# A change to a kernel

A Trainium2 kernel in raw Bass. Each change is traced through the code before it is run; then its result is given, and at the end why.

## The inputs

From the reference program:

~~~python
D_MODEL = 1024
BATCH = 1
SEQ = 512
DEPTH = 1
MEM_LEN = 256
MIX_WIDTH = D_MODEL
GDN_HEADS = 4
GDN_HEAD_DIM = 128
GDN_WIDTH = GDN_HEADS * GDN_HEAD_DIM
CFM_WIDTH = MIX_WIDTH - GDN_WIDTH
GDN_SHORT_CONV = 4
CHUNK = 64
CFM_KERNEL = 31
XATTN_HEADS = 4
XATTN_HEAD_DIM = D_MODEL // XATTN_HEADS
D_FF = 2816
FFN_CONV = 3
EPS = 1e-6
IN_COLS = 4 * GDN_WIDTH + 2 * GDN_HEADS + 2 * CFM_WIDTH
DEPTH_2 = 2
N_A_LAYERS = DEPTH_2 // 2
N_B_LAYERS = DEPTH_2 - N_A_LAYERS
RET_HEADS = 4
RET_QK_DIM = 256
RET_V_DIM = 512
RET_WIDTH = RET_HEADS * RET_V_DIM
RET_QK_WIDTH = RET_HEADS * RET_QK_DIM
RET_CHUNK = 128
ROPE_BASE = 10000.0
SB_HEADS = 8
SB_QK_DIM = 128
SB_V_DIM = 256
SB_QK_WIDTH = SB_HEADS * SB_QK_DIM
SB_WIDTH = SB_HEADS * SB_V_DIM
SB_BLOCK = 128
_drawn_inputs = setup_inputs
def setup_inputs(seed=0):
    out = dict(first_inputs(seed))
    for name, value in second_inputs(seed + 1).items():
        if name != "x":
            out[name + "_2"] = value
    return out
def setup_inputs(seed=0):
    import zlib
    import numpy as np
    out = dict(_drawn_inputs(seed))
    spreads = {}
    factors = {'cfm_ln_b': 3.114,
     'ffn_conv_b': 2.749,
     'ret_norm_post_2': 5.823,
     'kv_norm_2': 6.609,
     'sb_norm_pre_2': 6.175,
     'sb_norm_post_2': 6.991}
    for name, (base, spread) in spreads.items():
        noise = np.random.default_rng([zlib.crc32(name.encode()), seed]).standard_normal(out[name].shape)
        drawn = base * np.exp(spread * noise) if base else spread * noise
        out[name] = __import__('jax').numpy.asarray(drawn.astype(out[name].dtype))
    for name, factor in factors.items():
        out[name] = (out[name] * factor).astype(out[name].dtype)
    return out
~~~

## The kernel

This version passes the check below. Parts that the changes do not touch are left out, as marked.

~~~python
from contextlib import ExitStack
import numpy as np
import concourse.bass as bass
from concourse import mybir
F32 = mybir.dt.float32
F32R = mybir.dt.float32r
ALU = mybir.AluOpType
ACT = mybir.ActivationFunctionType
AXX = mybir.AxisListType.X
T = 512
NB = 4
EPS = 1e-6
# ... lines 13 to 38 left out
    def wait_ge(self, sem, value):
        if self.had.get(sem.name, 0) < value:
            self.had[sem.name] = value
            self.e.wait_ge(sem, value)
# ... lines 43 to 45 left out
    def wait_ge(self, *a, **k):
        return self
    def then_inc(self, *a, **k):
        return self
# ... lines 50 to 52 left out
class Halves:
    def __init__(self, first, last):
        self.both = first, last
# ... lines 56 to 111 left out
def program(nc, A, out):
    root = ExitStack()
    with root:
        def sem(n):
            return root.enter_context(nc.semaphore(n))
        def alloc(stack, name, shape, dt=F32):
            return stack.enter_context(nc.sbuf_tensor(name, shape, dt))
# ... lines 119 to 121 left out
        PS = [root.enter_context(nc.psum_tensor(f"ps{i}", [128, 512], F32)) for i in range(8)]
        RAW = [alloc(root, f"raw{i}", [128, SLAB]) for i in range(NRAW)]
        SH = [alloc(root, f"sh{i}", [128, SLAB], F32R) for i in range(NSPL)]
        SL = [alloc(root, f"sl{i}", [128, SLAB], F32R) for i in range(NSPL)]
# ... lines 126 to 131 left out
        ONE = alloc(root, "one", [128, 128])
        RB = alloc(root, "rb", [128, T])
        RC = alloc(root, "rc", [128, 16])
# ... lines 135 to 137 left out
        SPLIT = under("split", [128, 1280], F32R)
# ... lines 139 to 159 left out
            CA = [alloc(ph, f"ca{i}", [128, T]) for i in range(2)]
            VF = alloc(ph, "vf", [128, T])
            SS = alloc(ph, "ss", [128, 2, 128])
            SMV = alloc(ph, "smv", [128, 160])
            WAB = UW[0][:, 0:64]
            WABH = alloc(ph, "wabh", [128, 64], F32R)
            WABL = alloc(ph, "wabl", [128, 64], F32R)
            LNC = alloc(ph, "lnc", [128, 16])
            EG = [alloc(ph, f"eg{i}", [128, 2, 8]) for i in range(2)]
            MSUM = alloc(ph, "msum", [128, 256])
            Q2 = [alloc(ph, f"q2{i}", [128, 2, T]) for i in range(2)]
            EPQ = alloc(ph, "epq", [128, 1])
        X2H = Halves(alloc(root, "x2hd", [128, 4, T], F32R), X2HU)
        X2L = Halves(alloc(root, "x2ld", [128, 4, T], F32R), X2LU)
        H = alloc(root, "h", [128, 8, T])
        Y = alloc(root, "y", [128, 8, T])
        YR = RB
        with ExitStack() as ph:
            QX = [alloc(ph, f"qx{i}", [128, 2, T]) for i in range(2)]
            PM = [alloc(ph, f"pm{i}", [128, NB, 256]) for i in range(2)]
            PT = alloc(ph, "pt", [128, 2, T])
            SX = alloc(ph, "sx", [128, 16])
        with ExitStack() as ph:
            UP = [alloc(ph, f"up{i}", [128, T + 4]) for i in range(4)]
            UC = [alloc(ph, f"uc{i}", [128, T]) for i in range(4)]
        with ExitStack() as ph:
            CS = alloc(ph, "cs", [128, 2, T])
            DD = alloc(ph, "dd", [128, T])
            TM = [alloc(ph, f"tm{i}", [128, T]) for i in range(3)]
            SCL = under("scl", [128, 1280], F32R)
            SC = alloc(ph, "sc", [128, 1280])
            VL = alloc(ph, "vl", [128, NB, T], F32R)
            KQH = alloc(ph, "kqh", [128, 4, T], F32R)
            BN = alloc(ph, "bn", [128, NB, 10])
            SQB = TM + [alloc(ph, "sqb", [128, T])]
        with ExitStack() as ph:
            MH = alloc(ph, "mh", [128, 4, T], F32R)
            ML = alloc(ph, "ml", [128, 4, T], F32R)
            VLS = alloc(ph, "vls", [128, NB, T], F32R)
            ZZS, ZLS = [], []
            for i in range(2):
                ZLS.append(under(f"zl{i}", [128, 1280], F32R))
                ZZS.append(alloc(ph, f"zz{i}", [128, 1280]))
# ... lines 203 to 209 stand in the diff
        MRB = CM[:].rearrange("p a b -> p (a b)")
        QKS = (QK0, QK1)
        MXH = X2HU[:].rearrange("p k (a t) -> p (k a) t", a=2)
        MXL = X2LU[:].rearrange("p k (a t) -> p (k a) t", a=2)
        ABT = VF[0:8, :]
        G16 = DG[0:16, 0:128]
        MSQR = [CP[:, 3, 32 + 256 * i:288 + 256 * i] for i in range(2)]
        SOFF = [0, 512, 896, 1152]
        LONG = slice(0, SOFF[3])
        QR, KR = KQ[:, 0:2, :], KQ[:, 2:4, :]
        QRH, KRH, QRL, KRL = KQH[:, 0:2, :], KQH[:, 2:4, :], KQL[:, 0:2, :], KQL[:, 2:4, :]
        KS, QS = KQ[:, 0:2, :], KQ[:, 2:4, :]
        GR = ACC
        GS = ACC
        TRI, BLK = CM[:, 0, :], CM[:, 1, :]
        csh = {n: CH[:, i, :] for i, n in enumerate(CSH)}
        ab = SMV[:, 0:32].rearrange("p (b c) -> p b c", c=8)
        def sv(i, n=16):
            return SMV[:, 32 + i * 16:32 + i * 16 + n]
        def sv3(i):
            return sv(i).rearrange("p (b h) -> p b h", h=4)
        def prm(n, i=0):
            return PRM[:, PCOL[n] + i:PCOL[n] + i + 1]
        FIRST = [(0, 0), (0, 1), (1, 0), (1, 1), (0, 2), (1, 2), (0, 3), (1, 3), *((2, k) for k in range(4)),
                 *((i, k) for k in range(4, 8) for i in range(3))]
        def xsq(k):
            return XW[k // 2][:, k % 2 * T:k % 2 * T + T]
        def xt(k):
            return (QK0, ACC)[k // 4][:, k % 4, :]
        def mt(k):
            return GT[:, k // 2, (k % 2) * 256:(k % 2) * 256 + 256]
        def hd(x, h):
            return x[:, h * T:h * T + T]
        def h3(x, h):
            return hd(x, h).rearrange("p (b c) -> p b c", c=128)
        def g3(x):
            return x.rearrange("p (g c) -> p g c", c=64)
        def v4(x):
            return x[:].rearrange("p (h b c) -> p h b c", h=2, b=NB)
        RR = (slice(0, 64), slice(64, 128))
        CHUNKS = [(h, tb, par) for h in range(2) for tb in range(NB) for par in range(2)]
        R1, R2, R3, R4 = ([XW[i][:], UW[i][:]] for i in range(4))
# ... lines 252 to 292 left out
        stv, sta, stm = sig("stick_vec"), sig("stick_act"), sig("stick_ps")
        signals = [d_prm, d_prs, xsum, d_cst, d_wab, d_mem, d_cm, d_ch, d_cs, d_dd, d_sb, *d_x, *d_h, *d_w, hi, lo, used, xh, xl,
                   x2h, x2l, sq, sa, cs, ms, pw, dg, rw, rb, hs, zero, hvp, yr, cv, cva, wabh, wabl, lgt, lgp, dcv, dca, vtp, vts,
                   gmm, gdv, gac, ggp, memh, meml, memq, mems, glv, gla, tpd, tpa, tpp, kmv, vma, gtv, gta, lnv, lna, lnp,
                   lnq, onv, onp, onq, ya, yv, hv, axm, axv, axa, ffv, ffa, rtv, rta, rtm, rtg, stv, sta, stm]
        order = weight_order()
        at = {key: j for j, key in enumerate(order)}
# ... lines 300 to 347 left out
        def tensor_program(e):
# ... lines 349 to 351 left out
            def bank(i):
                for s, key in rel[i]:
                    pe.wait_ge(*s[key])
                return PS[i]
# ... lines 356 to 361 left out
            def one(dst, a, b, start, stop):
                return e.matmul(dst, a, b, start=start, stop=stop, skip_group_check=True)
# ... lines 364 to 383 left out
            def group(j0, moving, banks, nk=8, mt=1, ks=None, pre=None, post=None, lag=(0, 0, 1)):
                dst = [[PS[i] for i in b] for b in banks]
                ks = ks or range(nk)
                for r in range(nk + max(lag[:len(moving)])):
                    if r < nk and pre:
                        pre(ks[r])
                    now = [(i, r - lag[i], *m) for i, m in enumerate(moving) if 0 <= r - lag[i] < nk]
# ... lines 391 to 434 left out
            def h_sum(b, k, hf, first):
# ... lines 436 to 444 left out
                for tb in range(2):
                    t = one(PS[4][:, 2 * hf + tb:2 * hf + tb + 1], hsq(k)[:, tb * 128:tb * 128 + 128], ONE[:, 0:1],
                            first and tb == 0, k == (h_heads(b)[-1] if hf else 6 if H_PAIR[b] else 7))
                t.then_inc(*cs(("h", b, k, hf)))
            def h_row(b):
                pe.wait_ge(*dg[("h", b)])
                one(bank(HRB[b])[:], ONE[:], DG[:], True, True).then_inc(*rw(("h", b)))
# ... lines 452 to 469 left out
            one(PS[7][:], ONE[:], xsq(0), True, True).then_inc(*cs("x"))
# ... lines 471 to 648 left out
            def mem():
# ... lines 650 to 653 left out
                for tb in range(2):
                    t = one(b[:, tb:tb + 1], MSUM[:, tb * 128:tb * 128 + 128], ONE[:, 0:1], tb == 0, True)
# ... lines 656 to 660 left out
                one(bank(3)[:, 0:256], ONE[:], DG[:, 0:256], True, True).then_inc(*rw("mem"))
# ... lines 662 to 687 left out
            def cfm_norm():
# ... lines 689 to 694 left out
                one(b[:], ONE[:], CT, True, True).then_inc(*lnp("mean"))
# ... lines 696 to 700 left out
                one(b[:], ONE[:], CSQ[0][:], True, True).then_inc(*lnp("var"))
                rel[5] = [(lna, "ln")]
                yield
            def gdn_out(p):
                yield
                yield
                for h in range(2):
                    b = bank(ONB[p][h])
                    pe.wait_ge(*onv[(p, "sq", h)])
                    one(b[:], ONE[:], SQ[h][:], True, True).then_inc(*onp((p, h)))
# ... lines 711 to 714 left out
            for i, (kind, n) in enumerate(KEYS_GATES):
# ... lines 716 to 733 left out
            def y_sums(b, hf):
# ... lines 735 to 737 left out
                one(t7, ONE[:], SA[:, c], True, False)
                for k in range(apart, 8):
                    pe.wait_ge(*sq[("y", b, k, hf)])
                    t = one(t7, ONE[:], half(SQ, k % 4), False, k == 7)
# ... lines 742 to 759 left out
            def boundary(b, j0, moving):
# ... lines 761 to 770 left out
                for hf in range(2):
                    c = TH[hf]
                    for r in range(9):
# ... lines 774 to 777 left out
                        now = [(i, r - i // 2, *m) for i, m in enumerate(moving) if 0 <= r - i // 2 < 8]
# ... lines 779 to 814 left out
            def attend(h):
# ... lines 816 to 818 left out
                for u in range(2):
                    B = 4 + u
                    b = bank(B)
# ... lines 822 to 828 left out
                    rel[B] = [(axa, ("e", h, 2 * u + 1))]
# ... lines 830 to 832 left out
                for mb in range(2):
                    B = 4 + mb
                    b = bank(B)
# ... lines 836 to 839 left out
                    rel[B] = [(axa, ("pt", h, mb))]
                yield
                for et in range(2):
                    B = 4 + et
                    b = bank(B)
# ... lines 845 to 850 left out
                    rel[B] = [(x2l, ("2o", 2 * h + et))]
# ... lines 852 to 869 left out
            for part, (a0, b0) in enumerate(FFN):
# ... lines 871 to 890 left out
            def retain(h):
                for s in range(NB):
                    n = (4 - s) * 128
                    B = 4 + s % 2
                    b = bank(B)
# ... lines 896 to 901 left out
                    rel[B] = [(rtv, ("sc", h, s))]
                    yield
                for tb in range(NB):
                    B = 6 + tb % 2
                    b = bank(B)
                    pe.wait_ge(*rtv[("sl", h, 3)])
                    for s in range(tb + 1):
                        pe.wait_ge(*rtv[("v", h, s)])
                        c = slice(SOFF[s] + (tb - s) * 128, SOFF[s] + (tb - s) * 128 + 128)
                        t = three(b[:], SPLIT[:, c], SCL[:, c], VH[:, s, :], VL[:, s, :], s == 0, s == tb)
                    t.then_inc(*rtm(("o", h, tb)))
                    rel[B] = [(rtv, ("n", h, tb))]
# ... lines 914 to 918 left out
                for et in range(4):
                    B = 4 + et % 2
                    b = bank(B)
# ... lines 922 to 925 left out
                    rel[B] = [(x2l, (f"2r{h // 2}", (h % 2) * 4 + et))]
# ... lines 927 to 929 left out
            for h in range(4):
                if h == 0:
                    boundary(3, j, [(X, "b3")] * 3)
                for i in range(4):
                    if h:
                        slab(j + i, X, "b3", at_bank=[i])
                    rel[i] = [(rtv, ("tm", h, i))]
                bg.drain()
                tokens(j + 4, X, "b3", RVB[h])
                for tb in range(NB):
                    rel[RVB[h][tb]] = [(rtv, ("v", h, tb))]
                bg.add(retain(h))
                tokens(j + 8, X, "b3", (0, 1, 2, 3))
                for tb in range(NB):
                    rel[tb] = [(rta, ("g", h, tb))]
                gated[h] = True
                j += 12
                if h % 2:
                    src = f"2r{h // 2}"
                    group(j, [(X2, src)] * 3, [[0], [1], [2]], pre=lambda k: bg.drain() if k == 4 else None)
                    for m in range(8 if h == 1 else 4):
                        if m >= 3:
                            slab(j + m, X2, src, at_bank=[m % 4])
                        rel[m % 4] = [(yv, ("y4", 1, m)) if h == 3 else (ya, ("y4", m))]
                    if h == 3:
                        last_four(4, j, X2, src)
                    j += 8
            flow = {"z": 0, "hold": False, "g": set(), "v": set()}
            def weights(p, h):
                ZZ = ZZS[h]
                if p + h == 0:
                    yield
                for s in range(NB):
                    n = (4 - s) * 128
                    B = 4 + s % 2
                    b = bank(B)
                    pe.wait_ge(*stv[("q", p, 1)])
                    t = one(b[:, 0:n], KS[:, h, s * 128:s * 128 + 128], QS[:, h, s * 128:T], True, True)
                    t.then_inc(*stm(("z", p, h, s)))
                    rel[B] = [(stv, ("z", p, h, s))] + ([(sta, ("z", p, h, s))] if n > 128 else [])
                    if s % 2:
                        yield
# ... lines 972 to 993 stand in the diff
                    while flow["hold"] or (p, 2 * h + et) not in flow["g"] or p not in flow["v"]:
                        yield
                    B = 6 + et
                    b = bank(B)
                    for s in range(NB):
                        n = (4 - s) * 128
                        pe.wait_ge(*stv[("wl", p, h, s // 2)])
                        pe.wait_ge(*stv[("v", p, s)])
                        c = slice(h * 256 + et * 128, h * 256 + et * 128 + 128)
                        w = slice(SOFF[s], SOFF[s] + n)
                        t = three(b[:, T - n:T], VH[:, s, c], VLS[:, s, c], ZH[:, w], ZL[:, w], s == 0, s == 3)
                    t.then_inc(*stm(("o", p, h, et)))
                    rel[B] = [(stv, ("o", p, h, et))]
                    yield
            M2 = (MH, ML)
            def sout(p):
                src = f"2s{p}"
                if p == 3:
                    group(j, [(M2, src)] * 2, [[0, 1], [2, 3]], nk=4, mt=2, pre=lambda k: bg.drain() if k == 2 else None)
                for n in range(4 if p < 3 else 2):
                    bb = [2 * (n % 2), 2 * (n % 2) + 1]
                    if p < 3:
                        slab(j + n, M2, src, nk=4, mt=2, at_bank=bb)
                    for m in range(2):
                        rel[bb[m]] = [(yv, ("y5", p, 2 * n + m)) if p else (ya, ("y5", 2 * n + m))]
                if p == 3:
                    last_four(5, j, M2, src, 4, 2)
            for p in range(4):
                if p == 0:
                    boundary(4, j, [(X, "b4"), (X, "b4"), (X2, "2b4")])
                for i in range(4):
                    if p:
                        slab(j + i, X if i < 2 else X2, "b4" if i < 2 else "2b4", at_bank=[i])
                    while flow["z"] < 2 * p:
                        bg.tick()
                    rel[i] = [(stv, ("k" if i < 2 else "q", p, i % 2))]
                bg.drain()
                for part in (weights, values):
                    for h in range(2):
                        bg.add(part(p, h))
                j += 4
                if p:
# ... lines 1036 to 1039 left out
                for part in ("gv" if p == 3 else "vg"):
                    if part == "v":
                        tokens(j, X, "b4", SVB[p])
                        for tb in range(NB):
                            rel[SVB[p][tb]] = [(stv, ("v", p, tb))]
                        flow["v"].add(p)
                    else:
                        for kk in range(4):
                            slab(j + kk, X2, "2b4", at_bank=[kk])
                            rel[kk] = [(stv, ("g", p, kk))]
# ... lines 1050 to 1055 left out
        def scalar_program(e):
# ... lines 1057 to 1065 left out
            def ahead(n):
                while st["hi"] < min(n, NS):
# ... lines 1068 to 1071 left out
                    e.activation(SH[j % NSPL][:], RAW[j % NRAW][:], ACT.Copy).then_inc(*hi(j))
# ... lines 1073 to 1089 left out
            def y_rstd(b, hf):
# ... lines 1091 to 1094 left out
                e.activation(YR[:, TH[hf]], PS[7][:, TH[hf]], ACT.Ln, scale=1.0 / 1024, bias=EPB[:]).then_inc(
                    *yr((b, hf, "ln")))
                ac.wait_ge(*yr[(b, hf, "ln")])
                e.activation(YR[:, TH[hf]], YR[:, TH[hf]], ACT.Exp, scale=-0.5).then_inc(*yr((b, hf)))
# ... lines 1099 to 1103 left out
            def tile_hi(b, k, hf, g, dst, s, key, free):
                ac.wait_ge(*hv[(b, k, hf)])
                ac.wait_ge(*free)
                e.activation(dst[:, k, TH[hf]], H[:, k, TH[hf]], ACT.Copy, scale=prm(g[0], g[1] + k)).then_inc(
# ... lines 1108 to 1110 left out
            for k in range(8):
                ac.wait_ge(*d_x[k][k])
                e.activation(XH[:, k, :], xt(k), ACT.Copy, scale=prm("norm_g", k)).then_inc(*xh(("x", k)))
# ... lines 1114 to 1117 left out
            e.activation(WABH[:], WAB, ACT.Copy).then_inc(*wabh(0))
            ac.wait_ge(*zero["eps"])
            ac.wait_ge(*cs["x"])
            e.activation(RB[:], PS[7][:], ACT.Ln, scale=1.0 / 1024, bias=EPB[:]).then_inc(*yr(("x", "ln")))
            ac.wait_ge(*yr[("x", "ln")])
            e.activation(RB[:], RB[:], ACT.Exp, scale=-0.5).then_inc(*yr("x"))
# ... lines 1124 to 1149 left out
            def relu_exp(p):
                ac.wait_ge(*dcv[("diff", p, 1)])
                e.activation(UA[p], UA[p], ACT.Relu, scale=-1.0).then_inc(*dca(("relu", p)))
                ac.wait_ge(*dca[("relu", p)])
                e.activation(UA[p], UA[p], ACT.Exp, scale=-1.0).then_inc(*dca(("dec", p)))
            def chain(p):
                QK = QKS[p]
                yield
                for h in range(2):
                    ac.wait_ge(*cva[2 * p + h])
                    e.activation(Q2[p][:, h, :], QK[:, h, :], ACT.Square, scale=QSCALE).then_inc(*gac((p, "sq", h)))
# ... lines 1161 to 1164 left out
                e.activation(UT[p], PS[KBANK[p][0]][:], ACT.Copy).then_inc(*gac((p, "tl", 0)))
                yield
                for n_ in range(5):
                    yield
                    if n_ < 4:
                        ac.wait_ge(*gmm[(p, "tx", n_)])
                        e.activation(UT[p], PS[KBANK[p][0]][:], ACT.Copy).then_inc(*gac((p, "tl", n_ + 1)))
                    yield
                yield
                for h in range(2):
                    ac.wait_ge(*gmm[(p, "u", h)])
                    e.activation(hd(R3[p], h), PS[KBANK[p][h]][:], ACT.Copy).then_inc(*gac((p, "u", h)))
                yield
                for par in range(2):
                    ac.wait_ge(*gmm[(p, "w", par)])
                    dst = R1[p].rearrange("p (g q c) -> p g q c", q=2, c=64)[:, :, par, :]
                    e.activation(dst, g3(PS[KBANK[p][par]][:]), ACT.Copy).then_inc(*gac((p, "w", par)))
# ... lines 1182 to 1184 left out
                for h in range(2):
                    ac.wait_ge(*gmm[(p, "o", 7)])
                    e.activation(QK[:, h, :], PS[6 + h][:], ACT.Copy).then_inc(*gac((p, "ot", h)))
            def mem():
                for k in range(8):
                    ac.wait_ge(*d_mem["mem"])
                    e.activation(MXH[:, k, :], mt(k), ACT.Copy, scale=prm("mem_g", k)).then_inc(*memh(("m", k)))
# ... lines 1192 to 1198 left out
            def taps_gp(c):
                for j in range(31):
# ... lines 1201 to 1203 left out
                    if j == 0:
                        e.activation(ACC[:, c, :], src, ACT.Identity, scale=w, bias=prm("cb", c)).then_inc(*tpa((c, 0)))
                    else:
# ... lines 1207 to 1212 left out
                        gpb[("tmp", c, j)], gpb["last"] = tmps[j % 2], (c, j)
                        e.activation(tmps[j % 2], src, ACT.Copy, scale=w).then_inc(*tpa((c, j)))
# ... lines 1215 to 1225 left out
            e.activation(sv(0), sv(0), ACT.Exp, scale=-1.0).then_inc(*dca("exp"))
            ac.wait_ge(*dca["exp"])
            e.activation(sv(0), sv(0), ACT.Ln, bias=1.0).then_inc(*dca("ln"))
            e.activation(sv3(2), ab[:, :, 4:8], ACT.Exp, scale=-1.0).then_inc(*dca("beta"))
# ... lines 1230 to 1257 left out
            gpb["switch"] = gpb["last"]
# ... lines 1259 to 1261 left out
            def cfm_norm():
# ... lines 1263 to 1274 left out
                e.activation(CRS, PS[5][:], ACT.Ln, scale=1.0 / 512, bias=EPB[:]).then_inc(*lna("ln"))
                ac.wait_ge(*lna["ln"])
                e.activation(CRS, CRS, ACT.Exp, scale=-0.5).then_inc(*lna("rs"))
                yield
            def cfm_tail(c):
                ac.wait_ge(*lnv[("sc", c)])
                e.activation(ACC[:, c, :], ACC[:, c, :], ACT.Silu, bias=prm("lb", c)).then_inc(*lna(c))
                ac.wait_ge(*lna[c])
                ac.wait_ge(*used[39])
                e.activation(X2H[:, 4 + c, :], ACC[:, c, :], ACT.Copy).then_inc(*x2h(("2mix", 4 + c)))
            def gdn_out(p):
# ... lines 1286 to 1294 left out
                for h in range(2):
                    ac.wait_ge(*onp[(p, h)])
                    ac.wait_ge(*(onv[(0, "nrm", h)] if p else rw["mem"]))
                    e.activation(RS[h], PS[ONB[p][h]][:], ACT.Ln, scale=1.0 / 128, bias=EPQ[:]).then_inc(
                        *onq((p, "ln", h)))
                for h in range(2):
                    ac.wait_ge(*onq[(p, "ln", h)])
                    e.activation(RS[h], RS[h], ACT.Exp, scale=-0.5).then_inc(*onq((p, "rs", h)))
                for _ in range(2):
                    yield
            def head_hi(k):
                ac.wait_ge(*onv[(k // 2, "fin", k % 2)])
                e.activation(X2H[:, k, :], GT[:, k, :], ACT.Copy).then_inc(*x2h(("2mix", k)))
            def mem_v(cg, j):
                for tb in range(2):
# ... lines 1310 to 1312 left out
                    e.activation(VM[:, tb, cg * 512:cg * 512 + 512], PS[2 * cg + tb][:],
                                 ACT.Copy, scale=LNC[:, 2 + tb:3 + tb]).then_inc(*vma((cg, tb)))
            bg.drain()
            side.drain()
            for i, (kind, n) in enumerate(KEYS_GATES):
# ... lines 1318 to 1352 left out
            def y_first(y, b, m, j, bk, src_used=None):
# ... lines 1354 to 1356 left out
                e.activation(Y[:, m, :], PS[bk][:], ACT.Copy).then_inc(*ya((y, m)))
            def y_half(b, m, hf, j, mt=1):
                if b < 3:
# ... lines 1360 to 1362 left out
                    e.activation(Y[:, m, TH[hf]], src, ACT.Copy).then_inc(*ya((f"y{b}", m, hf)))
# ... lines 1364 to 1400 left out
            def attend(h):
# ... lines 1402 to 1404 left out
                for u in range(2):
# ... lines 1406 to 1408 left out
                    for v in range(2):
                        tb = 2 * u + v
                        e.activation(Pm[:, tb, :], PS[4 + u][:, v * 256:v * 256 + 256], ACT.Exp, scale=1.0 / 16,
                                     bias=SX[:, 4 + tb:5 + tb],
# ... lines 1413 to 1416 left out
                for mb in range(2):
# ... lines 1418 to 1420 left out
                    e.activation(PT[:, mb, :], PS[4 + mb][:], ACT.Copy).then_inc(*axa(("pt", h, mb)))
                yield
                for et in range(2):
                    ac.wait_ge(*axm[("o", h, et)])
                    ac.wait_ge(*used[47])
                    e.activation(X2H[:, 2 * h + et, :], PS[4 + et][:], ACT.Copy).then_inc(*x2h(("2o", 2 * h + et)))
# ... lines 1427 to 1444 left out
            for part, (a0, b0) in enumerate(FFN):
                n = 2 * (b0 - a0)
                src = f"2f{part}"
                def up_act(i, part=part, src=src, j=j):
# ... lines 1449 to 1451 left out
                    else:
                        ac.wait_ge(*ffv[("m", part, i)])
                        ac.wait_ge(*used[j - 1])
                        e.activation(X2H[:, i // 2, :], UC[(i - 1) % 4][:], ACT.Copy).then_inc(*x2h((src, i // 2)))
# ... lines 1456 to 1483 left out
            def retain(h):
                for s in range(NB):
                    c = slice(SOFF[s], SOFF[s] + (4 - s) * 128)
                    ac.wait_ge(*rtv[("sc", h, s)])
                    e.activation(SPLIT[:, c], SC[:, c], ACT.Copy).then_inc(*rta(("sh", h, s)))
# ... lines 1489 to 1495 left out
                for et in range(4):
# ... lines 1497 to 1502 left out
                    e.activation(X2H[:, kk, :], PS[4 + et % 2][:], ACT.Copy).then_inc(*x2h((f"2r{h // 2}", kk)))
                    if et % 2:
                        yield
            def rot_hi(h, q):
                ac.wait_ge(*rtv[("rot", h, q, 1)])
                e.activation((QRH, KRH)[q], (QR, KR)[q], ACT.Copy).then_inc(*rta(("qh", h, q)))
            FIRST_ROUT = at[("rout", 0)]
            gated = [False] * 4
            for h in range(4):
# ... lines 1512 to 1524 left out
                for tb in range(NB):
# ... lines 1526 to 1528 left out
                    e.activation(VH[:, tb, :], PS[RVB[h][tb]][:], ACT.Copy, scale=RC[:, tb:tb + 1]).then_inc(*rta(("v", h, tb)))
# ... lines 1530 to 1536 left out
                for tb in range(NB):
# ... lines 1538 to 1540 left out
                    e.activation(GR[:, tb, :], PS[tb][:], ACT.Silu, scale=RC[:, tb:tb + 1]).then_inc(*rta(("g", h, tb)))
# ... lines 1542 to 1551 left out
                    ahead(j + 7)
                    for m in range(8 if h == 1 else 4):
                        if m >= 3:
                            beat(2)
                            ahead(min(j + m + 5, j + 8) if h == 3 else j + m + 5)
                        if h == 1:
                            y_first("y4", 0, m, j + m, m if m < 3 else m % 4)
                        else:
                            y_square(4, m, Y[:, m, :], yv[("y4", 1, m)])
                    j += 8
            flow = {"z": 0, "hold": False, "g": set(), "v": set()}
            def weights(p, h):
                ZZ = ZZS[h]
                if p + h == 0:
                    yield
                for s in range(NB):
                    n, o = (4 - s) * 128, SOFF[s]
                    if n > 128:
                        ac.wait_ge(*stm[("z", p, h, s)])
                        ac.wait_ge(*stv[("z", p, h, s)])
                        if p:
                            ac.wait_ge(*stm[("o", p - 1, h, 1)])
                        e.activation(ZZ[:, o + 128:o + n], PS[4 + s % 2][:, 128:n], ACT.Copy).then_inc(
                            *sta(("z", p, h, s)))
                    if s % 2:
                        yield
                flow["z"] += 1
                e.preload_act_table_set("natural_log_exp_and_others")
                ac.wait_ge(*stv[("z", p, h, 3)])
                ac.wait_ge(*sta[("z", p, h, 2)])
                if h:
                    ac.wait_ge(*stm[("c", p, 0, 3)])
                elif p:
                    ac.wait_ge(*stm[("o", p - 1, 1, 1)])
                F = SP[:]
                e.activation(F, ZZ[:], ACT.Abs).then_inc(*sta(("abs", p, h)))
                ac.wait_ge(*sta[("abs", p, h)])
                e.activation(F, F, ACT.Exp, scale=-1.0).then_inc(*sta(("exp", p, h)))
                ac.wait_ge(*sta[("exp", p, h)])
                e.activation(F, F, ACT.Ln, bias=1.0).then_inc(*sta(("ln", p, h)))
                for _ in range(2):
                    yield
                ac.wait_ge(*stv[("sp", p, h)])
# ... lines 1595 to 1607 stand in the diff
                        yield
                    kk = 2 * h + et
                    ac.wait_ge(*stv[("o", p, h, et)])
                    if p:
                        ac.wait_ge(*used[at[("sout", 4 * p - 1)]])
                    e.activation(MH[:, kk, :], GS[:, kk, :], ACT.Copy).then_inc(*x2h((f"2s{p}", kk)))
                    yield
            def sout(p):
                if p == 3:
                    for k in range(4):
                        if k == 2:
                            bg.drain()
                        beat()
                    ahead(j + 6)
                for n in range(4 if p < 3 else 2):
                    if p < 3:
                        beat(2)
                        ahead(j + n + 5)
                    for m in range(2):
                        mm = 2 * n + m
                        if p == 0:
                            y_first("y5", 0, mm, j + n, 2 * (n % 2) + m)
                        elif p == 3:
                            y_square(5, mm, Y[:, mm, :], yv[("y5", 3, mm)])
# ... lines 1632 to 1638 stand in the diff
                                           (("spre", 0), X2H, x2h, "2b4", (used[fin(j - 8, 7, 0)], used[j - 1]))])
                for i in range(4):
                    if p:
                        beat(2)
                        ahead(j + i + 5)
                    while flow["z"] < 2 * p:
                        bg.tick()
                bg.drain()
                for part in (weights, values):
                    for h in range(2):
                        bg.add(part(p, h))
                j += 4
                if p:
                    flow["hold"] = True
                    sout(p - 1)
                    flow["hold"] = False
                    j += 4
                for part in ("gv" if p == 3 else "vg"):
                    for i in range(4):
                        if part == "g" or i < 3:
                            beat(2)
                            ahead(j + i + 5)
                        if part == "g":
                            ac.wait_ge(*stv[("g", p, i)])
                            e.activation(GS[:, i, :], GS[:, i, :], ACT.Silu).then_inc(*sta(("g", p, i)))
                            flow["g"].add((p, i))
                    if part == "v":
                        for tb in range(NB):
                            ac.wait_ge(*used[j + 3 if tb == 3 else (j + 3, tb)])
                            if p:
                                ac.wait_ge(*stm[("o", p - 1, 1, 1)])
                            e.activation(VH[:, tb, :], PS[SVB[p][tb]][:], ACT.Copy,
                                         scale=RC[:, tb:tb + 1]).then_inc(*sta(("v", p, tb)))
                            if tb % 2:
                                beat()
                        ahead(j + (8 if p == 3 else 9))
                        flow["v"].add(p)
                    j += 4
            while len(bg.todo) > 1:
                bg.tick()
            sout(3)
            boundary(5, j, 0, [], 2)
        def vector_program(e):
# ... lines 1682 to 1690 left out
            def low(n):
                while st["lo"] < min(n, NS):
                    j = st["lo"]
                    ve.wait_ge(*hi[j])
                    e.tensor_tensor(SL[j % NSPL][:], RAW[j % NRAW][:], SH[j % NSPL][:].bitcast(F32),
                                    ALU.subtract).then_inc(*lo(j))
# ... lines 1697 to 1709 left out
            for k in range(8):
                ve.wait_ge(*xh[("x", k)])
                e.scalar_tensor_tensor(XL[:, k, :], xt(k), prm("norm_g", k), XH[:, k, :].bitcast(F32), ALU.mult,
                                       ALU.subtract).then_inc(*xl(("x", k)))
# ... lines 1714 to 1721 left out
            e.tensor_tensor(WABL[:], WAB, WABH[:].bitcast(F32), ALU.subtract).then_inc(*wabl(0))
# ... lines 1723 to 1744 left out
            def decay():
# ... lines 1746 to 1749 left out
                e.tensor_tensor(sv(7), sv(4), sv(3), ALU.subtract).then_inc(*dcv("rest"))
# ... lines 1751 to 1754 left out
                for p in range(2):
                    for h in range(2):
# ... lines 1757 to 1759 left out
                        for par in range(2):
                            R = RR[par]
                            t = e.tensor_tensor(g3(UA[p][R, h * 256:h * 256 + 256]),
                                                b[R, :].rearrange("p (b q c) -> p b q c", q=2, c=64)[:, :, par, :],
                                                bc(sv3(3)[:, :, 2 * p + h][R], 64), ALU.subtract)
# ... lines 1765 to 1768 left out
            def chain(p):
# ... lines 1770 to 1839 left out
                for n in range(8):
# ... lines 1841 to 1843 left out
                    e.tensor_tensor(VN[R, :, tb, :], U4[R, :, tb, :],
                                    A_[R, 0:256].rearrange("p (h c) -> p h c", h=2), ALU.subtract).then_inc(
# ... lines 1846 to 1856 left out
            def mem():
                for k in range(8):
                    ve.wait_ge(*memh[("m", k)])
                    e.scalar_tensor_tensor(MXL[:, k, :], mt(k), prm("mem_g", k), MXH[:, k, :].bitcast(F32), ALU.mult,
                                           ALU.subtract).then_inc(*meml(("m", k)))
# ... lines 1862 to 2004 left out
            def head_lo(k):
                ve.wait_ge(*x2h[("2mix", k)])
                e.tensor_tensor(X2L[:, k, :], GT[:, k, :], X2H[:, k, :].bitcast(F32), ALU.subtract).then_inc(
# ... lines 2008 to 2010 left out
            for i, (kind, n) in enumerate(KEYS_GATES):
# ... lines 2012 to 2055 left out
            for k in range(8):
                if 0 < k < 5:
                    ve.wait_ge(*x2h[("2mix", 3 + k)])
                    e.tensor_tensor(X2L[:, 3 + k, :], ACC[:, k - 1, :], X2H[:, 3 + k, :].bitcast(F32),
                                    ALU.subtract).then_inc(*x2l(("2mix", 3 + k)))
# ... lines 2061 to 2078 left out
            def boundary(b, j, j0, gpost, pres):
# ... lines 2080 to 2084 left out
                def second(k, hf):
                    c = TH[hf]
                    ve.wait_ge(*hv[(b, k, hf)])
                    for g, hi_, lo_, s, s2, key in pres:
                        ve.wait_ge(*s[(key, k, hf)])
                        e.scalar_tensor_tensor(lo_[:, k, c], H[:, k, c], prm(g[0], g[1] + k), hi_[:, k, c].bitcast(F32),
                                               ALU.mult, ALU.subtract).then_inc(*s2((key, k, hf)))
# ... lines 2092 to 2124 left out
            def attend(h):
# ... lines 2126 to 2144 left out
                for et in range(2):
                    kk = 2 * h + et
                    ve.wait_ge(*x2h[("2o", kk)])
                    e.tensor_tensor(X2L[:, kk, :], PS[4 + et][:], X2H[:, kk, :].bitcast(F32), ALU.subtract).then_inc(
# ... lines 2149 to 2177 left out
            def late_lo():
                for part, i in late:
                    ve.wait_ge(*x2h[(f"2f{part}", i // 2)])
                    e.tensor_tensor(X2L[:, i // 2, :], UC[(i - 1) % 4][:], X2H[:, i // 2, :].bitcast(F32),
                                    ALU.subtract).then_inc(*x2l((f"2f{part}", i // 2)))
# ... lines 2183 to 2214 left out
            for part, (a0, b0) in enumerate(FFN):
# ... lines 2216 to 2248 left out
            def rot(h, q):
# ... lines 2250 to 2258 left out
                e.tensor_tensor(dst[:, 0, :], dst[:, 0, :], TM[2][:], ALU.subtract).then_inc(*rtv(("rot", h, q, 0)))
# ... lines 2260 to 2273 left out
            def score_lo(h, s):
                c = slice(SOFF[s], SOFF[s] + (4 - s) * 128)
                ve.wait_ge(*rta[("sh", h, s)])
                e.tensor_tensor(SCL[:, c], SC[:, c], SPLIT[:, c].bitcast(F32), ALU.subtract).then_inc(
                    *rtv(("sl", h, s)))
            def retain(h):
                for s in range(NB):
# ... lines 2281 to 2285 left out
                    e.tensor_tensor(SC[:, SOFF[s]:SOFF[s] + n], PS[4 + s % 2][:, 0:n], DD[:, 0:n],
# ... lines 2287 to 2299 left out
                for tb in range(NB):
# ... lines 2301 to 2314 left out
                    e.tensor_scalar(SQB[tb][:], b[:], BN[:, tb, 6:7], BN[:, tb, 8:9], ALU.subtract,
# ... lines 2316 to 2321 left out
                for et in range(4):
# ... lines 2323 to 2325 left out
                    e.tensor_tensor(X2L[:, kk, :], PS[4 + et % 2][:], X2H[:, kk, :].bitcast(F32),
                                    ALU.subtract).then_inc(*x2l((src, kk)))
# ... lines 2328 to 2330 left out
            for h in range(4):
# ... lines 2332 to 2340 left out
                for g in range(3):
                    beat(2)
                    low(j + 4 + g + 4)
                    if g:
                        q = g - 1
                        ve.wait_ge(*rta[("qh", h, q)])
                        e.tensor_tensor((QRL, KRL)[q], (QR, KR)[q], (QRH, KRH)[q].bitcast(F32), ALU.subtract).then_inc(
                            *rtv(("ql", h, q)))
                for tb in range(NB):
# ... lines 2350 to 2352 left out
                    e.scalar_tensor_tensor(VL[:, tb, :], PS[RVB[h][tb]][:], RC[:, tb:tb + 1],
                                           VH[:, tb, :].bitcast(F32), ALU.mult, ALU.subtract).then_inc(
# ... lines 2355 to 2358 left out
                bg.add(retain(h))
                for g in range(4):
                    low(j + 8 + g + 4)
                    beat(2)
                gated[h] = True
                j += 12
                if h % 2:
                    for k in range(8):
                        if k == 4:
                            bg.drain()
                        beat()
                        if k == 0:
                            low(j + 4)
                    for m in range(8 if h == 1 else 4):
                        if m >= 3:
                            beat(2)
                        if h == 3:
                            y_add(("y4", 1, m), m, j + m, m if m < 3 else m % 4, ya[("y4", m)])
                        low(j + m + 4)
                    j += 8
            flow = {"z": 0, "hold": False, "g": set(), "v": set()}
            def weights(p, h):
                ZZ = ZZS[h]
                if p + h == 0:
                    yield
                for s in range(NB):
                    o = SOFF[s]
                    ve.wait_ge(*stm[("z", p, h, s)])
                    ve.wait_ge(*d_sb["low"])
                    if p:
                        ve.wait_ge(*stm[("o", p - 1, h, 1)])
                    e.tensor_tensor(ZZ[:, o:o + 128], PS[4 + s % 2][:, 0:128], BIG[:], ALU.min).then_inc(
                        *stv(("z", p, h, s)))
                    if s % 2:
                        yield
                flow["z"] += 1
                yield
                ve.wait_ge(*sta[("ln", p, h)])
                ve.wait_ge(*stv[("z", p, h, 3)])
                e.scalar_tensor_tensor(SP[:], ZZ[:], 0.0, SP[:], ALU.max, ALU.add).then_inc(*stv(("sp", p, h)))
                yield
                yield
                ve.wait_ge(*sta[("sh", p, h)])
# ... lines 2402 to 2420 stand in the diff
                for et in range(2):
                    kk = 2 * h + et
                    while flow["hold"] or (p, kk) not in flow["g"] or p not in flow["v"]:
                        yield
                    ve.wait_ge(*stm[("o", p, h, et)])
                    ve.wait_ge(*sta[("g", p, kk)])
                    e.tensor_tensor(GS[:, kk, :], GS[:, kk, :], PS[6 + et][:], ALU.mult).then_inc(
                        *stv(("o", p, h, et)))
                    ve.wait_ge(*stv[("o", p, h, et)])
                    ve.wait_ge(*x2h[(f"2s{p}", kk)])
                    e.tensor_tensor(ML[:, kk, :], GS[:, kk, :], MH[:, kk, :].bitcast(F32), ALU.subtract).then_inc(
                        *x2l((f"2s{p}", kk)))
                    yield
            def sout(p):
                if p == 3:
                    for k in range(4):
                        if k == 2:
                            bg.drain()
                        beat()
                        if k == 0:
                            low(j + 4)
                for n in range(4 if p < 3 else 2):
                    if p < 3:
                        beat(2)
                    for m in range(2):
                        mm = 2 * n + m
                        if p:
                            y_add(("y5", p, mm), mm, j + n, 2 * (n % 2) + m,
                                  ya[("y5", mm)] if p == 1 else yv[("y5", p - 1, mm)])
                    low(j + n + 4)
            for p in range(4):
                if p == 0:
                    boundary(4, j - 8, j, ("rpost", 0), [(("kvn", 0), XH, XL, xh, xl, "b4"),
                                                         (("spre", 0), X2H, X2L, x2h, x2l, "2b4")])
                    ve.wait_ge(*rb[("h", 4)])
                for i in range(4):
                    if p:
                        beat(2)
                    while flow["z"] < 2 * p:
                        bg.tick()
                    ve.wait_ge(*used[j + i])
                    if p:
                        ve.wait_ge(*stm[("z", p - 1, 1, 3)])
                    if i < 2:
                        e.tensor_tensor(KS[:, i, :], PS[i][:], RB[:], ALU.mult).then_inc(*stv(("k", p, i)))
                    else:
                        e.scalar_tensor_tensor(QS[:, i - 2, :], PS[i][:], 128.0 ** -0.5, RB[:], ALU.mult,
                                               ALU.mult).then_inc(*stv(("q", p, i - 2)))
# ... lines 2469 to 2479 left out
                for part in ("gv" if p == 3 else "vg"):
                    if part == "v":
# ... lines 2482 to 2484 left out
                        for tb in range(NB):
                            ve.wait_ge(*sta[("v", p, tb)])
                            if p:
                                ve.wait_ge(*stm[("o", p - 1, 1, 1)])
                            e.scalar_tensor_tensor(VLS[:, tb, :], PS[SVB[p][tb]][:], RC[:, tb:tb + 1],
                                                   VH[:, tb, :].bitcast(F32), ALU.mult, ALU.subtract).then_inc(
                                *stv(("v", p, tb)))
# ... lines 2492 to 2495 left out
                    else:
                        for kk in range(4):
# ... lines 2498 to 2501 left out
                            e.tensor_tensor(GS[:, kk, :], PS[kk][:], RB[:], ALU.mult).then_inc(*stv(("g", p, kk)))
# ... lines 2503 to 2521 left out
        def pool_program(e):
# ... lines 2523 to 2567 left out
            def chain(p):
# ... lines 2569 to 2581 left out
                for n_, s in enumerate(LEVELS):
# ... lines 2583 to 2635 left out
            for i, (kind, n) in enumerate(KEYS_GATES):
# ... lines 2637 to 2663 left out
        def sync_program(e):
# ... lines 2665 to 2688 left out
            e.dma_start(ONE[:], A["cst"][1]).then_inc(*d_cst("one"))
# ... lines 2690 to 2696 left out
            for j in range(NRAW + 1, NS):
# ... lines 2698 to 2709 left out
                if j == last_ro + 7:
                    sy.wait_ge(*x2l[("2r1", 7)])
                    e.dma_start(BIG[:], A["sbc"][0]).then_inc(*d_sb("big"))
                    e.dma_start(LOW[:], A["sbc"][1]).then_inc(*d_sb("low"))
# ... lines 2714 to 2779 left out
    I = {k: np.asarray(v) for k, v in inputs.items()}
# ... lines 2781 to 2823 left out
~~~

## The check

Each version is built for the chip and then run in the instruction-level simulator with its race detector on. The run must end, and the outputs must be finite and agree with the reference within bounds. A version can fail by a data race, a semaphore race, a deadlock, NaN or inf, wrong values, a read of memory that it has not written, or a refusal by the build. The simulator fills memory that was never written with NaN and refuses most reads of bytes that still belong to an earlier tile.

## Change 1, to the kernel above

~~~diff
--- before.py
+++ after.py
@@ -203,7 +203,7 @@
             SPL = under("spl", [128, 1280], F32R)
             SP = alloc(ph, "sp", [128, 1280])
             ZHS = [alloc(ph, "zh", [128, 1280], F32R), SPL]
-            ONR = alloc(ph, "onr", [128, 128], F32R)
+            UPR = alloc(ph, "upr", [128, 128], F32R)
             BIG = alloc(ph, "big", [128, 128])
             LWR = under("lwr", [128, 128], F32R)
             LOW = alloc(ph, "low", [128, 128])
@@ -972,22 +972,26 @@
                 flow["z"] += 1
                 for _ in range(4):
                     yield
-                for s in range(NB):
-                    n = (4 - s) * 128
-                    B = 4 + s % 2
-                    b = bank(B)
-                    pe.wait_ge(*sta["lwr"])
-                    for i, part in enumerate((SPLIT, SPL)):
-                        pe.wait_ge(*(stv[("sl", p, h)] if i else sta[("sh", p, h)]))
-                        for q in range(s, 3):
-                            m = (4 - q) * 128
-                            one(b[:, n - m:n], LWR[:] if q == s else ONR[:], part[:, SOFF[q]:SOFF[q] + m],
-                                i == 0 and q == s, False)
-                    t = one(b[:, n - 128:n], LWR[:].bitcast(F32) if s == 3 else ONE[:], SP[:, SOFF[3]:], s == 3, True)
+                b = bank(4)
+                pe.wait_ge(*sta["lwr"])
+                pe.wait_ge(*stv[("sp", p, h)])
+                last = SP[:, SOFF[3]:]
+                one(b[:, 384:T], LWR[:].bitcast(F32), last, True, True).then_inc(*stm(("c", p, h, 3)))
+                yield
+                for s in (2, 1, 0):
+                    pe.wait_ge(*stv[("c", p, h, s + 1)])
+                    pe.wait_ge(*sta[("sh", p, h)])
+                    pe.wait_ge(*stv[("sl", p, h)])
+                    if s == 2:
+                        one(b[:, 384:T], UPR[:].bitcast(F32), last, False, False)
+                    for q, m in ((s + 1, UPR), (s, LWR)):
+                        for part in (SPLIT, SPL) if q < 3 else ():
+                            t = one(b[:, q * 128:T], m[:], part[:, SOFF[q]:SOFF[q + 1]], False, part is SPL and q == s)
                     t.then_inc(*stm(("c", p, h, s)))
-                    rel[B] = [(stv, ("c", p, h, s))]
-                    if s % 2:
+                    if s:
                         yield
+                rel[4] = [(stv, ("c", p, h, 0))]
+                yield
             def values(p, h):
                 ZH, ZL = ZHS[h], ZLS[h]
                 for et in range(2):
@@ -1595,13 +1599,15 @@
                 e.activation(SPLIT[:, LONG], SP[:, LONG], ACT.Copy).then_inc(*sta(("sh", p, h)))
                 for _ in range(2):
                     yield
-                for s in range(NB):
+                for s in (3, 2, 1, 0):
                     n, o = (4 - s) * 128, SOFF[s]
+                    if s:
+                        yield
+                        ac.wait_ge(*stm[("c", p, h, s - 1)])
                     ac.wait_ge(*stv[("c", p, h, s)])
                     e.activation(ZHS[h][:, o:o + n], ZZ[:, o:o + n], ACT.Exp)
                     e.activation(ZZ[:, o:o + n], ZZ[:, o:o + n], ACT.Exp).then_inc(*sta(("w", p, h, s)))
-                    if s % 2:
-                        yield
+                yield
             def values(p, h):
                 for et in range(2):
                     while flow["hold"] or (p, 2 * h + et) not in flow["g"] or p not in flow["v"]:
@@ -1632,7 +1638,7 @@
             for p in range(4):
                 if p == 0:
                     ac.wait_ge(*d_sb["low"])
-                    e.activation(ONR[:], ONE[:], ACT.Copy)
+                    e.activation(UPR[:], LOW[:], ACT.Identity, scale=-1.0, bias=1.0)
                     e.activation(LWR[:], LOW[:], ACT.Copy).then_inc(*sta("lwr"))
                     rg_end = used[at[("rg", 15)]]
                     boundary(4, j - 8, j, [(("kvn", 0), XH, xh, "b4", (rg_end, rg_end)),
@@ -2402,19 +2408,18 @@
                 e.tensor_tensor(SPL[:, LONG], SP[:, LONG], SPLIT[:, LONG].bitcast(F32),
                                 ALU.subtract).then_inc(*stv(("sl", p, h)))
                 yield
-                for s in range(NB):
+                for s in (3, 2, 1, 0):
                     n, o = (4 - s) * 128, SOFF[s]
                     ve.wait_ge(*stm[("c", p, h, s)])
-                    e.tensor_tensor(ZZ[:, o:o + n], ZZ[:, o:o + n], PS[4 + s % 2][:, 0:n], ALU.subtract).then_inc(
+                    e.tensor_tensor(ZZ[:, o:o + n], ZZ[:, o:o + n], PS[4][:, T - n:T], ALU.subtract).then_inc(
                         *stv(("c", p, h, s)))
-                    if s % 2:
-                        if s == 3:
-                            weights_lo(p, h, 0)
-                        yield
-                weights_lo(p, h, 1)
+                    if s == 0:
+                        weights_lo(p, h, 1)
+                    yield
+                weights_lo(p, h, 0)
             def weights_lo(p, h, i):
                 c = slice(SOFF[2 * i], (SOFF[2], 1280)[i])
-                ve.wait_ge(*sta[("w", p, h, 2 * i + 1)])
+                ve.wait_ge(*sta[("w", p, h, 2 * i)])
                 e.tensor_tensor(ZLS[h][:, c], ZZS[h][:, c], ZHS[h][:, c].bitcast(F32), ALU.subtract).then_inc(
                     *stv(("wl", p, h, i)))
             def values(p, h):
~~~

### Trace

1. Hunks in order.
 - Allocation: `ONR` becomes `UPR`, same [128,128] F32R.
 - PE `weights`: banks 4 and 5 alternating become bank 4 only. The s order becomes 3, 2, 1, 0, with new waits on `stv c` and `stv sp`. It reads SP, SPLIT, SPL, LWR and UPR.
 - ACT `weights`: the loop is reversed, with a new wait on `stm c (s-1)`. It writes ZHS[h] and ZZ.
 - ACT setup: UPR is written from LOW.
 - DVE `weights`: the loop is reversed and reads `PS[4][:, T - n:T]`. The `weights_lo` calls are swapped and wait on `w 2*i`.

2. Space and writer of UPR. It replaces a buffer of equal bytes. `e.activation(UPR[:], LOW[:], ACT.Identity, scale=-1.0, bias=1.0)` stands after `ac.wait_ge(*d_sb["low"])`. It has no increment, but the following LWR copy increments `lwr`; the Trainium skill's PSUM page states that ScalarE's queue is strict FIFO, and PE waits `sta["lwr"]` before any use. Immediate bias 1.0 also appears in the Ln call, and Identity in `taps_gp`. Printed lines hold no remaining ONR. Legal and written in time.

3. Arithmetic, with SOFF = 0, 512, 896, 1152.
 - s=3: LWR times SP[1152:1280] goes to columns 384:512.
 - s=2: UPR on the same 128 columns at 384:512 makes LWR+UPR = ones on block 3. q=3 yields the empty tuple, then q=2 LWR reads 896:1152 (256 wide) into 256:512.
 - s=1: UPR reads 896:1152 into 256:512; LWR reads 512:896 (384) into 128:512.
 - s=0: UPR reads 512:896 into 128:512; LWR reads 0:512 into 0:512.
 
 The old sums were LWR on block s plus ones on each later block, right-aligned. The new sums are identical, and DVE's `T - n:T` gives 384, 256, 128 and 0 as starts. UPR is 1-LOW, so the pair adds to one exactly.

4. Do the written bits support this? The s=3 matmul has start=True, which by the Trainium skill's PSUM page clears the whole bank's bits and sets those of columns 384:512. At s=2 start is False: 384:512 accumulates, and 256:384 has clear bits and is overwritten. At s=1, 128:256 is fresh; at s=0, 0:128 is fresh. In each case the UPR matmul touches only columns already written. `stop` is set at the last matmul of each step, the next continues with start False, and `one` passes skip_group_check. A synchronised read in mid-group is allowed by the same page.

5. Does PE meet DVE in bank 4? PE waits `stv c (s+1)` before step s, and DVE waits `stm c s` before reading. The opening `bank(4)` waits the release left by z s=2, covering both the DVE and ACT readers. The z of the next head reuses bank 4 under `rel[4] = [(stv, ("c", p, h, 0))]`, the last read. Bank 5 keeps its z s=3 release.

6. PE operands: c 3 reads SP after `stv sp`; the split reads come after `sh` and `sl`. The F32 bitcast of UPR matches SP's F32. Covered.

7. ZHS[1] is SPL, so for h=1 the Exp overwrites what PE reads. Slice q of SPL is read at step q (LWR) and at step q-1 (UPR). Exp of s waits `stm c (s-1)`: slice 2 is written after c 1, slice 1 after c 0, slice 0 after `stv c 0`, which follows `stm c 0`. Slice 3 of SPL is never a matmul operand. The new wait exactly closes this hazard.

8. SP reuse: the next head's Abs waits `stm[("c", p, 0, 3)]`, which is now the first step, while SP's tail is read again at s=2 and SPLIT to s=0. Would that wait be too weak? If background generators run one after another, ACT has already waited `stm c 0` in its s=1 trip of head 0. If they alternated, the old ACT would have stopped at head 1's Abs, needing c 3 of head 0, before issuing `sh` of head 0, which PE needs for c 3. That would deadlock the passing code, so the heads run in sequence there. The Abs, the next SPLIT copy and DVE's SPL write are all ordered behind c 0. The stale wait is harmless.

9. Yields, ignoring the shared initial one.
 - PE: 2 + 4 + 1 + 2 + 1 = 10.
 - ACT: 2 + 2 + 2 + 3 + 1 = 10.
 - DVE: 2 + 1 + 2 + 1 + 4 = 10.
 
 Formerly all three had 8, so alignment is kept. By segment, counted from 0:
 - Segment 6: PE c 3, DVE c 3.
 - Segment 7: PE c 2, DVE c 2, ACT w 3 after `stm c 2`.
 - Segment 8: c 1, with w 2.
 - Segment 9: c 0; DVE then calls `weights_lo(1)`, needing w 2 of segment 8. ACT does w 1 and w 0, needing DVE's c 0, issued before that DVE wait.
 
 No cycle appears.

10. `weights_lo(p,h,1)` covers 896:1280, needing w 2 and w 3; w 3 was issued earlier. `weights_lo(p,h,0)` covers 0:896, needing w 0 and w 1, and w 1 precedes w 0. PE's `values` waits wl 0, now the later one, then wl 1; both are issued by one engine, so either order of waiting is satisfied. The body of `sig` is left out; its increments and waits share keys here.

11. Foreground use of bank 4: k, q, g and, for p below 3, `sout` use banks 0 to 3 and `values` uses 6 and 7. The v tokens use `SVB[p]`, whose value is left out. Each pair of heads now takes 20 ticks instead of 16, and bank 4 is held across yields, so an SVB entry of 4 late in p=3 would matter. At p=0 the tokens overlap the z work, which makes banks 4 and 5 unsuitable there. The printed lines establish no conflict, and this stays the residual risk.

12. Drains: `values` depends on the flow flags, which are set at unchanged foreground points. The `flow["z"]` loop still ticks until both z parts are issued, so added ticks only move work into later ticks or drains.

13. Weighing: the riskiest new access is ACT's Exp into SPL while PE still takes UPR products from it, closed by `ac.wait_ge(*stm[("c", p, h, s - 1)])`. Next is the single accumulating bank, closed by `pe.wait_ge(*stv[("c", p, h, s + 1)])`. The forecast is a pass, with the unseen SVB as the main doubt.

Verdict before the run: it passes the check (chance of passing: 84 in 100).

### Result

The version passed the check. It also gave the right result on a Trainium2 chip.

## Why change 1 passed

A near version failed with a data race:

~~~text
RaceCondition: Single-core race (core 0)
READ(sp) without proper synchronization with prior op WRITE(spl) which is Activation instruction #833, but this READ is only synchronized with Activation instructions through #830.
Prior Instruction I-11772 : ACT Activation wait:S[stick_vec]>=31 out=[dt.float32r@spl_set+1152:[[1280, 128], [1, 128]]] in=[dt.float32@zz1_set+1152:[[1280, 128], [1, 128]], 0, 1, 0] func=ActivationFunctionType.Exp 
[cut]
~~~

From that version to this one:

~~~diff
--- before.py
+++ after.py
@@ -1602,8 +1602,11 @@
                 for s in (3, 2, 1, 0):
                     n, o = (4 - s) * 128, SOFF[s]
+                    if s:
+                        yield
+                        ac.wait_ge(*stm[("c", p, h, s - 1)])
                     ac.wait_ge(*stv[("c", p, h, s)])
                     e.activation(ZHS[h][:, o:o + n], ZZ[:, o:o + n], ACT.Exp)
                     e.activation(ZZ[:, o:o + n], ZZ[:, o:o + n], ACT.Exp).then_inc(*sta(("w", p, h, s)))
-                    yield
+                yield
             def values(p, h):
                 for et in range(2):
~~~

The easiest place to break is head 1, where `ZHS` selects `SPL`. `e.activation(ZHS[h][:, o:o + n], ZZ[:, o:o + n], ACT.Exp)` then overwrites operands of the cumulative sums. The old ascending loop read block q last at step q, so waiting for `stv c q` was enough. The descending loop reads block q again, against UPR, at step q-1. `ac.wait_ge(*stm[("c", p, h, s - 1)])` holds each Exp until that later read has finished; block 0 has no later read.

The near version lacks this wait. Its message names the write at `spl_set+1152` from `zz1_set+1152`, the s=3 Exp of head 1, and a READ(sp). The pairing of SP with SPL shows that they share bytes, as the in-place subtraction into `SPL` suggests; the body of `under` is left out. The reader is likely `one(b[:, 384:T], UPR[:].bitcast(F32), last, False, False)`. Both it and the Exp waited for `stv c 3`; the matmul's other waits, `sh` and `sl`, are earlier than the Exp, so nothing ordered the two. The yield now stands before the wait, which moves the Exps of blocks 3, 2 and 1 one segment later in ACT's stream, to the segment of the PE step that each waits for; the number of yields is unchanged. The deciding rule, that a write must follow the last read of the same bytes, comes from the message together with the code.

The trace in hindsight. The forecast was right. Step 7 decided it by finding the new wait, but it is false on the block that failed in the near version. "Slice 3 of SPL is never a matmul operand": columns 1152:1280 of SPL share bytes with `last`, which PE reads at c 3 and again at c 2; `values` also reads them through `ZH[:, w]`. The s=3 wait for c 2 is therefore needed. The recounts hold: 10 yields per engine against 8 before, c 3 in segment 6, w 3 in segment 7, and `weights_lo` slices 0:896 and 896:1280.

Step 8 rests partly on the background scheduler, step 10 on `sig` and step 11 on `SVB`, all left out. The pass settles the SVB doubt for the check, and the chip result was right too.

To carry over. When a block loop is reversed or its sums are made incremental, find the new last read of every block, and check that each in-place overwrite waits for it. Include views that share bytes under another name, such as SP and SPL here.
